# A change to a kernel

A Trainium2 kernel in Tile. Each change is traced through the code before it is run; then its result is given, and at the end why.

## The inputs

From the reference program:

~~~python
D_MODEL = 1024
BATCH = 1
SEQ = 512
DEPTH = 2
CHUNK = 64
N_A_LAYERS = DEPTH // 2
N_B_LAYERS = DEPTH - N_A_LAYERS
HEAD_DIM = 64
N_MIX_HEADS = (3 * D_MODEL // 4) // HEAD_DIM
D_MIX = N_MIX_HEADS * HEAD_DIM
N_MEM_HEADS = 4
D_MEMQ = D_MODEL - D_MIX
N_MEM = 256
LORA_W = 64
LORA_A = 64
LORA_V = 32
LORA_G = 128
LN_X_EPS = 64e-5
RMS_EPS = 1e-6
LEFT_CHUNKS = 8
BAND = (LEFT_CHUNKS + 1) * CHUNK
PAD_LEN = LEFT_CHUNKS * CHUNK
REL_CLIP = 256
REL_TABLE = CHUNK + REL_CLIP
D_FF = 256 * ((8 * D_MODEL // 3 + 255) // 256)
CONV_W = 3
kernel_name = 'hybrid_rwkv7_chunkattn_yoco_mem'
~~~

The reference program's inputs, by name, type and shape:

~~~text
x: float32 [1, 512, 1024]
mem: float32 [1, 256, 1024]
mem_norm: float32 [1024]
ln1: float32 [2, 1024]
ln2: float32 [2, 1024]
w_out: float32 [2, 1024, 1024]
w_mem_kv: float32 [2, 1024, 512]
ffn_in: float32 [2, 1024, 5632]
ffn_conv: float32 [2, 3, 2816]
ffn_conv_b: float32 [2, 2816]
ffn_out: float32 [2, 2816, 1024]
a_w_in: float32 [1, 1024, 2560]
a_mu_rkv: float32 [1, 3, 768]
a_mu_x: float32 [1, 3, 1024]
a_w0: float32 [1, 768]
a_w1: float32 [1, 1024, 64]
a_w2: float32 [1, 64, 768]
a_a0: float32 [1, 768]
a_a1: float32 [1, 1024, 64]
a_a2: float32 [1, 64, 768]
a_g1: float32 [1, 1024, 128]
a_g2: float32 [1, 128, 768]
a_k_k: float32 [1, 768]
a_k_a: float32 [1, 768]
a_r_k: float32 [1, 12, 64]
a_lnx_w: float32 [1, 768]
a_lnx_b: float32 [1, 768]
a_mu_v: float32 [0, 1024]
a_v0: float32 [0, 768]
a_v1: float32 [0, 1024, 32]
a_v2: float32 [0, 32, 768]
ln_kv: float32 [1024]
w_kv: float32 [1024, 1536]
b_w_in: float32 [1, 1024, 1024]
b_rel: float32 [1, 12, 320]
ln_f: float32 [1024]
~~~

## The kernel

This version passes the check below. Parts that the changes do not touch are left out, as marked.

~~~python
import math
from contextlib import ExitStack
import numpy as np
import concourse.bass as bass
import concourse.tile as tile
from concourse import mybir
from concourse._compat import with_exitstack
F32 = mybir.dt.float32
F32R = mybir.dt.float32r
AF = mybir.ActivationFunctionType
ALU = mybir.AluOpType
AX = mybir.AxisListType
I32 = mybir.dt.int32
PSUM = bass.MemoryType.PSUM
P = 128
S = 512
KD = 8
NPAIR = 6
NFF = 22
NMEM = 256
NCH = 8
RMS_EPS = 1e-6
LN_X_EPS = 64e-5
WIDE_K, WIDE_Y = (2, 3), (1, 2)
RS_K = 0.7232077432987396
RS_B, RS_C = -0.653698263378653, 0.8934251408618696
RS_D, RS_E = -3.069160394934084, 2.756275598910502
_VEC = [
# ... lines 29 to 37 left out
VOFF = {}
# ... lines 39 to 42 left out
NVEC = _o
_CST = [("ident", 128), ("ones_d", 2), ("blk1", 128), ("blkc", 128), ("hs1", 2), ("hsm", 2),
        ("m1", 128), ("i64", 64), ("x0", 128)]
COFF = {}
# ... lines 47 to 50 left out
NCST = _o
# ... lines 52 to 54 left out
    def put(name, a):
        o, n = COFF[name]
        c[:, o:o + n] = a
    i = np.arange(P)
    same = (i[:, None] // 64) == (i[None, :] // 64)
# ... lines 60 to 73 left out
def weave(gens, tc=None):
    live = [[g[0], float(g[1]), 0.0, 0.0, g[2] if len(g) > 2 else 0, None] for g in gens]
    now = 0.0
    while live:
        free = [e for e in live if e[5] is None or e[5]()]
        ready = [e for e in free if e[3] <= now]
        if not ready:
# ... lines 81 to 95 left out
        e[2] += cost
        e[3] = now + wait
W_AT = {"whi0": 0, "whi1": 32, "whi2": 0, "wlo0": 32, "wlo1": 0, "wlo2": 32}
W_NARROW = 16
@with_exitstack
def trunk_kernel(ctx, tc, A, out):
    nc = tc.nc
    PE, V, SC, GP = nc.tensor, nc.vector, nc.scalar, nc.gpsimd
    cp = ctx.enter_context(tc.tile_pool(name="cp", bufs=1))
    wp = ctx.enter_context(tc.tile_pool(name="wp", bufs=3))
    dp = ctx.enter_context(tc.tile_pool(name="dp", bufs=1, space=bass.MemoryType.DRAM))
    turns, held = {"whi": 0, "wlo": 0}, set()
    def wtile(name, dt=F32R, tag=None, at=None):
        if name in turns:
            n = turns[name]
            while (name, n) in held:
                n = (n + 1) % 3
            turns[name] = (n + 1) % 3
            tag = f"{name}{n}"
            at = W_AT[tag] if at is None else at
        else:
            at = at or 0
        t = wp.tile([P, 1056], dt, name=name, tag=tag or name, bufs=1 if name in turns else 2)
        return t[:, at:at + 1024]
    banks = {}
    def open_banks(stack, **n):
        for k, b in n.items():
            banks[k] = stack.enter_context(tc.tile_pool(name="ps" + k, bufs=b, space=PSUM))
    open_banks(ctx, D=2)
    cst = cp.tile([P, NCST], F32, name="cst")
    vec = cp.tile([P, NVEC + 28], F32, name="vec")[:, :NVEC]
    r1h = cp.tile([P, KD, S], F32R, name="r1h", tag="r1h")
    r1l = cp.tile([P, KD, S], F32R, name="r1l", tag="r1l")
    acc = cp.tile([P, S], F32, name="acc")
    rho = cp.tile([P, S], F32, name="rho")
    rc = cp.tile([P, 12], F32, name="rc")[:, :4]
    def C(name, lo=0, n=None):
        o, w = COFF[name]
        return cst[:, o + lo:o + lo + (w if n is None else n)]
    def Vc(name, i):
        return vec[:, VOFF[name][0] + i:VOFF[name][0] + i + 1]
    def ps_d(shape=(P, S)):
        return banks["D"].tile(list(shape), F32, name="psd", tag="psd")
    def ps_s(shape=(P, S)):
        return banks["S"].tile(list(shape), F32, name="pss", tag="pss")
    def ps_l(shape=(P, S)):
        return banks["L"].tile(list(shape), F32, name="psl", tag="psl")
    def ps_f():
        return banks["F"].tile([P, S], F32, name="psf", tag="psf")
    def ups():
        return ps_s((P, 8, 64))
    def open_tmp(stack, n):
        banks["tmp"] = stack.enter_context(tc.tile_pool(name="ep", bufs=n))
    def tmp(dt=F32, shape=(P, S)):
        return banks["tmp"].tile(list(shape), dt, name="tmp", tag="tmp")
    lo_on = [0]
    raw_at = [None]
    def split_w(raw, n, src=None, pin=lambda i: i, first=False, hold=False):
        hi = wtile("whi")
        lo = wtile("wlo")
        high = lambda: pin(SC.copy(hi[:, :n], raw))
        def low():
            if src is not None:
                pin(SC.activation(lo[:, :n], raw, AF.Copy, scale=-1.0))
                GP.dma_start(lo[:, :n], src, accum_op=ALU.add)
            else:
                pin(V.tensor_tensor(lo[:, :n], raw, hi[:, :n], op=ALU.subtract))
        first, second = (low, high) if first else (high, low)
        first()
        if hold:
            return hi, lo, second
        second()
        return hi, lo
    def raw_w(src, n=1024):
        raw = wtile("wraw", F32)
        raw_at[0] = nc.sync.dma_start(raw[:, :n], src)
        return raw[:, :n]
    def load_w(src, n=1024, lo=None):
        return split_w(raw_w(src, n), n, src if (lo_on[0] if lo is None else lo) else None)
    def mm3(ps, wh, wl, ah, al, start, stop):
        PE.matmul(ps, wh, ah, start=start, stop=False)
        PE.matmul(ps, wh, al, start=False, stop=False)
        PE.matmul(ps, wl, ah, start=False, stop=stop)
    K8 = list(range(8))
    KO = [0, 2, 4, 6, 1, 3, 5, 7]
    dense_at = [None]
    def behind_dense():
        return tc.issue_after(dense_at[0].ins)
    def dense(ps, units, act, order=None, start=True, stop=True):
        ks = [(w, j, k) for w, kk in units for j, k in enumerate(kk)]
        if order is not None:
            ks = [next(q for q in ks if q[2] == k) for k in order]
        for n, ((wh, wl), j, k) in enumerate(ks):
            ah, al = act(k)
            PE.matmul(ps, wh[:, j * P:(j + 1) * P], ah, start=start and n == 0, stop=False)
            dense_at[0] = PE.matmul(ps, wh[:, j * P:(j + 1) * P], al, start=False, stop=False)
            yield 432
        for n, ((wh, wl), j, k) in enumerate(ks):
            dense_at[0] = PE.matmul(ps, wl[:, j * P:(j + 1) * P], act(k)[0], start=False,
                                    stop=stop and n == len(ks) - 1)
            if n % 2 or n == len(ks) - 1:
                yield 432 if n % 2 else 216
    def run(g):
        for y in g:
            assert not callable(y) or y()
    def pair_of(h_, l_):
        return lambda k: (h_[:, k], l_[:, k])
    def split_to(h_, l_, src):
        SC.copy(h_, src)
        V.tensor_tensor(l_, src, h_, op=ALU.subtract)
    def rsqrt_small(pool, a, n, r=None):
        if r is None:
            r = pool.tile([P, 8], F32, name="rsq", tag="rsq")
        y, q, u = (pool.tile([P, 8], F32, name="rsq" + x, tag="rsq" + x) for x in "yqu")
# ... lines 210 to 218 left out
    def rsqrt_steps(pool, a, n):
        r = pool.tile([P, 8], F32, name="rsq", tag="rsq")
        q = pool.tile([P, 8], F32, name="rsq2", tag="rsq2")
        V.tensor_scalar(r[:, :n].bitcast(I32), a.bitcast(I32), -0.5, 1597463007.0, op0=ALU.mult, op1=ALU.add)
        for _ in range(3):
            V.tensor_tensor(q[:, :n], r[:, :n], r[:, :n], op=ALU.mult)
            V.scalar_tensor_tensor(q[:, :n], q[:, :n], -0.5, a, op0=ALU.mult, op1=ALU.mult)
            V.scalar_tensor_tensor(r[:, :n], q[:, :n], 1.5, r[:, :n], op0=ALU.add, op1=ALU.mult)
        return r
    def norm_tile(src, m, gain, h_, l_):
        if gain is not None and m == KD - 1:
            scaled_split(src, m, gain, h_, l_)
        sq = acc if m == 0 else tmp()
        SC.activation(sq[:], src, AF.Square)
        if m:
            V.tensor_tensor(acc[:], acc[:], sq[:], op=ALU.add)
        if gain is not None and m < KD - 1:
            scaled_split(src, m, gain, h_, l_)
    def scaled_split(src, m, gain, h_, l_):
        return (SC.activation(h_[:, m], src, AF.Copy, scale=Vc(gain, m)),
                V.scalar_tensor_tensor(l_[:, m], src, Vc(gain, m), h_[:, m], op0=ALU.mult, op1=ALU.subtract))
    norm_at = [None]
    na, nr = (cp.tile([P, 8], F32, name=n_) for n_ in ("na", "nr"))
    def norm_steps(acc_, rho_, n=4, rc_=None, tied=False, apart=False, into=(None, None), root=None):
# ... lines 243 to 248 left out
        a = into[0] or cp.tile([P, 8], F32, name="rha", tag="rha")
        V.tensor_scalar(a[:, :n], ps[:, 0:2 * n:2], RMS_EPS, None, op0=ALU.add)
        r = root(cp, a[:, :n], n) if root else rsqrt_small(cp, a[:, :n], n, into[1])
        if rc_ is not None:
            V.tensor_copy(rc_[:, :n], r[:, :n])
        yield n * 220, 4000
# ... lines 255 to 263 left out
    def norm_rho(*args):
        run(norm_steps(*args))
    def mem_attention(l, score, cost, dst, pr_tile, pt_tile):
        prs, pts = {}, {}
        def rows(f, hh):
            st = cp.tile([P, 16], F32, name="mst", tag="mst", bufs=2)
# ... lines 270 to 286 left out
        def turn(f, hh):
            for kt in range(2):
                ps = ps_s()
                for qt in range(4):
                    o = (qt % 2) * 256 + kt * P
                    PE.transpose(ps[:, qt * P:(qt + 1) * P], prs[f, hh, qt // 2][:, o:o + P], C("ident"))
                yield 430
                t_ = pts[f, hh, kt] = pt_tile(f, hh, kt)
                SC.copy(t_, ps[:])
        def values(f):
            pso = ps_s()
            for kt in range(2):
                for hh in range(2):
                    hs = slice(hh * 64, hh * 64 + 64)
                    PE.matmul(pso[hs, :], vm[l][:, kt, (f * 2 + hh) * 64:(f * 2 + hh + 1) * 64], pts[f, hh, kt],
                              start=kt == 0, stop=kt == 1)
            yield 1720
            dst(f, pso)
# ... lines 305 to 314 left out
    def mem_cost(score):
        return 2 * (2 * (2 * score + 2 * 430) + 1720)
    def out_ahead(l, act, order, n, pre):
        for m in range(n):
            w = load_w(A["w_out"][l, m])
            ps = ps_d()
            pre.append((w, ps))
            yield from dense(ps[:], [(w, K8)], act, order=order, stop=False)
    def out_proj(l, act, taken, xT, order, pre=(), done=()):
        for m in range(KD):
            if m < len(pre):
                w, ps = pre[m]
                run(dense(ps[:], [(w, K8)], act, order=[k for k in order if k not in done], start=False))
            else:
                w = load_w(A["w_out"][l, m])
                ps = ps_f() if m in (2, 3) else ps_d()
                run(dense(ps[:], [(w, K8)], act, order=order))
            V.tensor_tensor(xT[:, m], xT[:, m], ps[:], op=ALU.add)
            next(taken)
    T2, T3, T1, T4 = range(4)
    def ffn(l, hp, U, T, new_x, xT, after=None, tokens=None):
        (Uh, Ul), (Th, Tl) = U, T
        gain = f"ln2_{l}"
        sp = hp.tile([P, 7, S], F32, name="sp", tag="sp")
        hid32 = {j: sp[:, j] for j in range(7)}
        XU = lambda o, h: [tuple(t[:, 2 * k + o, h * 256:h * 256 + 256] for t in (Uh, Ul)) for k in range(4)]
        XT = lambda i: [tuple(t[:, 2 * k + i // 2, i % 2 * 256:i % 2 * 256 + 256] for t in (Th, Tl)) for k in range(4)]
        def prod(ps, w, x, late=False):
            (wh, wl), o, *ol = w
            ol = ol[0] if ol else o
            for ks in ((0, 1, 2), (3,)) if late else (range(4),):
                for k in ks:
                    for n in range(2):
                        PE.matmul(ps, wh[:, o + k * P:o + k * P + P], x[k][n], start=k == n == 0, stop=False)
                for k in ks:
                    PE.matmul(ps, wl[:, ol + k * P:ol + k * P + P], x[k][0], start=False, stop=k == 3)
        pinned = [True]
        def keep(ins):
            return tc.keep_in_program_order(ins) if pinned[0] else ins
        h1, h2 = slice(0, 256), slice(256, 512)
        G1, S2, G2, V2, S3, S1, V1 = range(7)
        S4 = V1
        class Seven:
            def __init__(self, j):
                self.j = j
            def load(self):
                self.raw = hp.tile([P, 7, S], F32, name="raw", tag="raw", bufs=2)
                self.second = A["ffn_in"][l, self.j].rearrange("a p s -> p a s")[:, :, S:2 * S]
                nc.sync.dma_start(self.raw[:, G2:V2 + 1], self.second)
                for o, a in ((V1, 1), (G1, 0)):
                    nc.sync.dma_start(self.raw[:, o], A["ffn_in"][l, self.j, a][:, 0:S])
            def pair(self, o):
                return self.raw[:, o:o + 2].rearrange("p a s -> p (a s)")
            def rest_apart(self):
                self.lows = [tmp(F32R) for _ in range(2)]
                for n, low in enumerate(self.lows):
                    SC.activation(low[:], self.raw[:, G2 + n], AF.Copy, scale=-1.0)
                    GP.dma_start(low[:], self.second[:, n], accum_op=ALU.add)
            def rest(self):
                self.low = wtile("wlv", tag="wraw", at=W_NARROW)
                keep(SC.activation(self.low[:], self.pair(G2), AF.Copy, scale=-1.0))
                GP.dma_start(self.low[:].rearrange("p (a s) -> p a s", a=2), self.second, accum_op=ALU.add)
            def sums(self):
                raw = self.raw
                keep(V.tensor_tensor(raw[:, S3:S1 + 1], raw[:, G1:V2 + 1:3],
                                     raw[:, V1:V1 + 1].to_broadcast([P, 2, S]), op=ALU.add))
            def sum2(self):
                raw = self.raw
                keep(V.tensor_tensor(raw[:, S2], raw[:, S1], raw[:, G1], op=ALU.add))
            def sum4(self):
                raw = self.raw
                keep(V.tensor_tensor(raw[:, S4], raw[:, S2], raw[:, G2], op=ALU.add))
            def sum4_apart(self):
                keep(SC.copy(self.raw[:, S4], self.raw[:, S2]))
                GP.dma_start(self.raw[:, S4], self.second[:, 0], accum_op=ALU.add)
            def high(self, what, n=1024):
                hi = wtile("whi", at=W_NARROW)
                keep(SC.copy(hi[:, :n], self.pair(what) if n > S else self.raw[:, what]))
                return hi
            def lower(self, what, hi, n=1024):
                lo = wtile("wlo", at=W_NARROW)
                keep(V.tensor_tensor(lo[:, :n], self.pair(what) if n > S else self.raw[:, what], hi[:, :n], op=ALU.subtract))
                return hi, lo
            def end1(self):
                g, f4 = self.g, self.f4
                keep(V.tensor_tensor(g[:], g[:], f4[:], op=ALU.add))
            def endr(self):
                keep(V.tensor_tensor(self.g[:], self.g[:], rho[:], op=ALU.mult))
            def endt(self):
                keep(SC.activation(x32[self.j % 2][:, 7], self.g[:], AF.Copy, scale=Vc(f"cw0_{l}", self.j)))
            def end3b(self):
                keep(V.scalar_tensor_tensor(self.c[:, 2:S], self.g[:, 0:S - 2], Vc(f"cw0_{l}", self.j), self.c[:, 2:S],
                                            op0=ALU.mult, op1=ALU.add))
            def endd(self):
                GP.dma_start(self.c[:, 2:S], x32[self.j % 2][:, 7, 0:S - 2], accum_op=ALU.add)
            def end2(self):
                keep(SC.activation(self.c[:], self.g[:], AF.Identity, scale=Vc(f"cw2_{l}", self.j), bias=Vc(f"cb_{l}", self.j)))
            def end3(self):
                c, g, j = self.c, self.g, self.j
                keep(V.scalar_tensor_tensor(c[:, 1:S], g[:, 0:S - 1], Vc(f"cw1_{l}", j), c[:, 1:S], op0=ALU.mult, op1=ALU.add))
            def end4(self):
                keep(SC.activation(self.c[:], self.c[:], AF.Gelu))
            def end5(self):
                keep(V.tensor_tensor(hid32[self.j], self.v[:], self.c[:], op=ALU.mult))
            def frame(self, prev2, prev, nxt, norm=None, ending=None):
                first = prev is None
                if nxt:
                    nxt.load()
                f1, f2, f3, self.f4 = (ps_f() for _ in range(4))
                g = self.g = tmp()
                prod(f1[:, h1], (self.gs, 0), XU(0, 0))
                if first:
                    hv = self.hv
                    self.h31 = self.high(S3)
                else:
                    hv = self.high(G2)
                keep(SC.copy(g[:, h1], f1[:, h1]))
                if first:
                    prod(self.f4[:, h1], ((hv, self.lows[0]), 0), XU(1, 0), True)
                if norm and not first:
                    run(norm)
                w31 = self.lower(S3, self.h31)
                if prev:
                    prev.end1()
                    prev.endr()
                prod(f2[:, h1], (self.gs, S), XT(T2), first)
                if first:
                    w4 = self.lower(S4, self.high(S4, S), S)
                if nxt and prev:
                    prev.end2()
                    prev.endt()
                elif prev:
                    next(ending)
                    next(ending)
                keep(V.tensor_tensor(g[:, h2], g[:, h1], f2[:, h1], op=ALU.subtract))
                if nxt and prev:
                    prev.end3()
                    prev.endd()
                if nxt:
                    nxt.sums()
                    nxt.sum2()
                    nxt.rest()
                    nxt.sum4_apart()
                if nxt and prev2:
                    prev2.end4()
                    prev2.end5()
                c = self.c = tmp()
                prod(f1[:, h2], (w31, 0), XT(T3))
                keep(V.tensor_tensor(c[:, h1], f1[:, h2], g[:, h2], op=ALU.subtract))
                if first:
                    next(norm)
                prod(f3[:, h2], (w31, S), XT(T1))
                if nxt:
                    nxt.gs = nxt.lower(G1, nxt.high(G1))
                else:
                    next(ending)
                if first:
                    next(norm)
                else:
                    w4 = self.lower(S4, self.high(S4, S), S)
                v = self.v = tmp()
                prod(f3[:, h1], ((hv, self.lows[1]), S, 0) if first else ((hv, self.low), S), XT(T4))
                keep(V.tensor_tensor(v[:].rearrange("p (a s) -> p a s", a=2), c[:, h1].unsqueeze(1).to_broadcast([P, 2, 256]),
                                     f3[:].rearrange("p (a s) -> p a s", a=2), op=ALU.add))
                keep(V.tensor_tensor(g[:, h2], g[:, h2], f3[:, h2], op=ALU.subtract))
                if nxt:
                    nxt.h31 = nxt.high(S3)
                else:
                    next(ending)
                if not first:
                    prod(self.f4[:, h1], ((hv, self.low), 0), XU(1, 0))
                prod(self.f4[:, h2], (w4, 0), XU(1, 1))
            def after_gate(self):
                self.end4()
                self.end5()
        def ending():
            j = NFF - 1
            last7 = made[j - 1]
            src = A["ffn_in"][l, j]
# ... lines 494 to 500 left out
            made[j - 3].end4()
            made[j - 3].end5()
            made[j - 2].end4()
            yield
# ... lines 505 to 510 left out
            last7.endr()
            made[j - 2].end5()
            wv = split_w(wv_raw, 1024, None, keep, hold=True)
            last7.end2()
# ... lines 515 to 524 left out
            tile21.end2()
            last7.end5()
            tile21.end3()
            tile21.end3b()
            tile21.end4()
            tile21.end5()
            yield
        BLOCK = {"g1": 0, "v1": 1, "g2": 2, "v2": 3}
        def fetch(raw, *names, add=False):
            for name in names:
                src = A["ffn_out7"][l, BLOCK[name]].rearrange("p (k s) -> p k s", k=7)
                for k in range(0, 7, 2):
                    ks = slice(k, min(k + 2, 7))
                    if add:
                        GP.dma_start(raw[:, ks], src[:, ks], accum_op=ALU.add)
                    else:
                        nc.sync.dma_start(raw[:, ks], src[:, ks])
                add = True
        def operand(t):
            return t[:, 0:7, h1], t[:, 0:7, h2]
        def two_parts(hl, src, pin=lambda i: i):
            n = src.shape[1]
            for ks in (slice(0, 4), slice(4, n)):
                pin(SC.copy(hl[0][:, ks], src[:, ks]))
                pin(V.tensor_tensor(hl[1][:, ks], src[:, ks], hl[0][:, ks], op=ALU.subtract))
        def chunk(raw, c, spare=False):
            n = 2 if c < 3 else 1
            s_ = raw[:, 2 * c:2 * c + n].rearrange("p k s -> p (k s)")
            if spare and c > 1:
                hi, lo = (t[:, 2 * c - 4:2 * c - 4 + n].rearrange("p k s -> p (k s)") for t in (Th, Tl))
            else:
                hi = wtile("whi")[:, :n * S]
                lo = wtile("wlo")[:, :n * S]
            SC.copy(hi, s_)
            V.tensor_tensor(lo, s_, hi, op=ALU.subtract)
            return hi, lo, n
        def rows(pss, act, k0, ch, first, last):
            hi, lo, n = ch
            for t, ps in pss:
                ts = slice(t * P, t * P + P)
                for i in range(n):
                    for a in act:
                        PE.matmul(ps[:], a[:, k0 + i, ts], hi[:, i * S:i * S + S],
                                  start=bool(first) and (first is True or t in first) and a is act[0] and i == 0, stop=False)
            for t, ps in pss:
                ts = slice(t * P, t * P + P)
                for i in range(n):
                    PE.matmul(ps[:], act[0][:, k0 + i, ts], lo[:, i * S:i * S + S], start=False, stop=bool(last) and t in last and i == n - 1)
        def seventh(pss, raw, act, first=True, last=True, read=None, side=()):
            pss, side = list(enumerate(pss)), iter(side)
            if read is None:
                for c in range(4):
                    rows(pss, act, 2 * c, chunk(raw, c), first and c == 0, (0, 1) if last and c == 3 else ())
                    next(side, id)(0)
                return
            chs = [chunk(raw, c, True) for c in range(4)]
            for p in pss:
                for c in range(4):
                    rows([p], act, 2 * c, chs[c], first and c == 0, (0, 1) if c == 3 else ())
                    next(side, id)(0)
                read(p[0])
        def plain(pss, half, cs, new, ends=(), order=(0, 1, 2, 3), side=(), at=None):
            side = iter(side)
            for c in cs:
                raw = raw_w(A["ffn_outp"][l, half, c])
                if at is not None:
                    at.append(raw_at[0])
                rows([(t, pss[t]) for t in order], (Th, Tl), 2 * c, (*split_w(raw, 1024), 2),
                     c == 0 and new, c == 3 and ends)
                next(side, id)(0)
        def out_by_seven():
            raw, rs = (hp.tile([P, 7, S], F32, name="raw", tag="raw", bufs=2) for _ in range(2))
# ... lines 597 to 602 left out
            def scaled(th, t, mh, src=None):
                o = blk(th, t, mh)
                SC.activation(o, o if src is None else src, AF.Copy, scale=sc(th, t))
            def closed(th, t, mh, ps):
                o = blk(th, t, mh)
                V.scalar_tensor_tensor(o, ps[:], sc(th, t), o, op0=ALU.mult, op1=ALU.add)
            pa, pb = ([ps_f() for _ in two] for _ in two)
            at = []
            plain(pa + pb, 0, range(3), (0, 1, 2, 3), at=at)
            with tc.issue_after(at[1].ins):
                fetch(raw, "g1")
            with tc.issue_after(at[2].ins):
                fetch(rs, "v1", "v2")
            two_parts(operand(Uh), hd(x0, h1))
# ... lines 617 to 632 left out
            plain(pa + pb, 0, (3,), (), ())
            seventh(pa, raw, operand(Uh), first=False)
            fetch(raw, "g1", "v1")
            for t in two:
# ... lines 637 to 656 left out
            for t in two:
# ... lines 658 to 660 left out
                scaled(0, t, 1)
            seventh(pb, rs, operand(Ul), first=False)
            fetch(rs, "v2")
            for t in two:
                closed(1, t, 0, pb[t])
            sl = hp.tile([P, 7, S], F32R, name="sl", tag="raw", bufs=2)
# ... lines 667 to 680 left out
            def read(t):
                closed(0, t, 1, pe[t])
                if tokens:
                    tokens.out(0, (t,), blk)
                else:
                    if t:
                        after.meanwhile()
                    after.turn(0, 1, blk, (t,))
            seventh(pe, rs, operand(sl), first=False, read=read,
                    side=() if tokens else [id, after.load, *side(1, 1), lambda _: after.post((4, 5, 6, 7), h2)])
            if not tokens:
# ... lines 692 to 695 left out
        for m in range(KD):
            yield
            x2[m % 2] = x_ = tmp()
            if m == 6:
                made[0].gs = made[0].lower(G1, made[0].high(G1))
            if m == 3:
                made[0].rest_apart()
            if m == 7:
                made[0].hv = made[0].high(G2)
            if m < KD - 1:
                norm_tile(xT[:, m], m, gain, Uh, Ul)
# ... lines 707 to 746 left out
    HS = (top, bot)
    actx = ExitStack()
    open_banks(actx, S=4, L=2)
    open_tmp(actx, 6)
    lp = actx.enter_context(tc.tile_pool(name="lp", bufs=1))
    kmT0 = lp.tile([P, 2, NMEM], F32, name="kmT0")
    vm0 = lp.tile([P, 2, 256], F32, name="vm0")
    vm = {0: vm0}
    kv1 = dp.tile([2, P, 2, 256], F32, name="kv1", tag="kv1")
    gsh = lp.tile([P, S], F32R, name="gsh")
    gsl = lp.tile([P, S], F32R, name="gsl")
    zw = lp.tile([P, S], F32R, name="zw")
    E = lp.tile([P, NCH, 65], F32, name="E")
    Tt3 = lp.tile([P, 3, NCH, 64], F32, name="Tt3")
    Tts = [Tt3[:, n_] for n_ in range(3)]
    om = lp.tile([P, 18], F32, name="om")
    blk1 = lp.tile([P, P], F32R, name="blk1")
    zs = lp.tile([P, S], F32R, name="zs")
    kneg = lp.tile([P, 6], F32, name="kneg")
    oka, kah = (lp.tile([P, 6], F32, name=n_) for n_ in ("oka", "kah"))
    aw0h = lp.tile([P, 12], F32, name="aw0h")
    Xs = [lp.tile([P, 8, 16], F32, name="Xs" + "ab"[n_]) for n_ in range(2)]
    kp = actx.enter_context(tc.tile_pool(name="kp", bufs=1))
    def kt_(name, shape=(P, S), bufs=None, dt=F32):
        if bufs is None:
            return kp.tile(list(shape), dt, name=name, tag=name)
        return kp.tile(list(shape), dt, name=name, tag=name, bufs=bufs)
    def flat(t, n):
        return t[:].rearrange("p a b c -> p (a b c)").rearrange("p (m s) -> p m s", m=n)
    def bc8(ap):
        return ap.unsqueeze(1).to_broadcast([P, 8, 64])
    def lora_load(idx):
        raw = wtile("wraw", F32)
        nc.sync.dma_start(raw[:], A["lora"][idx])
        return raw
# ... lines 782 to 784 left out
    xs += [flat(kt_("AR", (P, NCH, 2, 64), bufs=2), 2) for _ in range(2)]
    lraw = wtile("wraw", F32)
    for m in range(KD):
        nc.sync.dma_start(xs[m // 2][:, m % 2], A["xT"][:, m])
# ... lines 789 to 791 left out
    nc.sync.dma_start(vec[:, 24:], A["vec"][:, 24:])
    kraw = wtile("wraw", F32)
    nc.sync.dma_start(kraw[:], A["wA"][1])
    nc.sync.dma_start(cst, A["cst"])
# ... lines 796 to 806 left out
    mrc = lp.tile([P, 4], F32, name="mrc")
    def lora_split(idx, raw, parts=1):
        hi, lo = zip(*((wtile("whi"), wtile("wlo"))
                       for _ in range(2)))
        held.update((n_, (turns[n_] + 1 + i_) % 3) for n_ in turns for i_ in range(2))
        mraw = flat(kt_("KB", (P, NCH, 3, 64), bufs=2), 1)[:, 0, 0:1024]
        r3 = raw[:].rearrange("p (k f) -> p k f", k=8)
        m3 = mraw.rearrange("p (k f) -> p k f", k=8)
        n = 8 // parts
        for k in range(0, 8, n):
            s = slice(k * P, (k + n) * P)
            SC.copy(hi[0][:, s], raw[:, s])
            yield
            for nm, f0, f1 in ([("mux_w", 0, 64), ("mux_a", 64, 128)] if idx == 0 else [("mux_g", 0, 128)]):
                o = VOFF[nm][0] + k
                V.tensor_tensor(m3[:, k:k + n, f0:f1], r3[:, k:k + n, f0:f1],
                                vec[:, o:o + n].unsqueeze(2).to_broadcast([P, n, f1 - f0]), op=ALU.mult)
            SC.copy(hi[1][:, s], mraw[:, s])
            yield
        V.tensor_tensor(lo[0][:], raw[:], hi[0][:], op=ALU.subtract)
        V.tensor_tensor(lo[1][:], mraw, hi[1][:], op=ALU.subtract)
        yield list(zip(hi, lo))
    ls = lora_split(0, lraw, 2)
    for m in range(KD):
# ... lines 831 to 907 left out
    MEMKV_COST = 2 * (16 * 648 + 8 * 650) + 600
    def c3(ap):
        return ap.rearrange("p (c t) -> p c t", c=NCH)
# ... lines 911 to 926 left out
    rsc = lp.tile([P, 3], F32, name="rsc")
    for n_, v_ in enumerate((RS_B / 2, RS_D / 2, LN_X_EPS)):
        GP.memset(rsc[:, n_:n_ + 1], v_)
    def head_wide(src, fix, bank, tied=False):
        sq, hi, lo = tmp(), tmp(F32R), tmp(F32R)
        SC.activation(sq[:], src, AF.Square)
        split_to(hi[:], lo[:], sq[:])
        ps = bank()
        with behind_dense() if tied else ExitStack():
            PE.matmul(ps[:], blk1[:], hi[:], start=True, stop=False)
            PE.matmul(ps[:], blk1[:], lo[:], start=False, stop=True)
        a, y, sh = tmp(), tmp(), tmp()
# ... lines 939 to 948 left out
    U = [(c, h, HS[h], HS[1 - h]) for c in range(NCH) for h in range(2)]
    MC = 16 * 80
    d2s = [dp.tile([2, 8, 2, 4, NCH, 32], F32, name="d2" + "ab"[n_], tag="d2" + "ab"[n_]) for n_ in range(2)]
    def prepare(i, T):
        weight = lambda j: load_w(A["wA"][i * 3 + j], lo=i > 1 or (i == 1 and j == 2))
        if i:
            T["w"] = weight(1)
        wa = kt_("wa", (P, 2, P))
        for h in range(2):
            nc.sync.dma_start(wa[HS[h]], A["wa2"][i].rearrange("p (a f) -> p a f", a=2))
        wah = kt_("wah", (P, 2, P), dt=F32R)
        wal = kt_("wal", (P, 2, P), dt=F32R)
        split_to(wah[:], wal[:], wa[:])
        pz = ps_s()
# ... lines 963 to 972 left out
        SC.activation(th[:], pa[:], AF.Tanh, scale=0.5, bias=aw0h[:, i:i + 1])
        def proj(j, nm, nxt):
            w = T.pop("w")
            if nxt is not None:
                T["w"] = weight(nxt)
            ps = ps_d()
            yield from dense(ps[:], [(w, K8)], hact)
            p_ = tmp()
            V.tensor_tensor(p_[:], ps[:], rho[:], op=ALU.mult)
            d = kt_("v", bufs=2) if nm == "v" else kt_("krv", bufs=2)
            SC.activation(d[:], p_[:], AF.Copy, scale=om[:, j * 6 + i:j * 6 + i + 1])
            V.scalar_tensor_tensor(d[:, 1:S], p_[:, 0:S - 1], Vc("mu_" + nm, i), d[:, 1:S], op0=ALU.mult, op1=ALU.add)
            T[nm] = d
        dE = kt_("dE", (P, NCH), bufs=3)
        Ei = kt_("Ei")
        KB = kt_("KB", (P, NCH, 3, 64), bufs=2)
        AR = kt_("AR", (P, NCH, 2, 64), bufs=2)
# ... lines 990 to 993 left out
        def decay():
            cum = tmp()
            V.tensor_tensor_scan(cum[:], acc[:], sig[:], 0.0, op0=ALU.mult, op1=ALU.add)
            SC.activation(E[:, :, 1:65], c3(cum[:]), AF.Exp, scale=-math.exp(-0.5))
            SC.copy(dE[:], E[:, :, 64])
            SC.activation(Ei[:], cum[:], AF.Exp, scale=math.exp(-0.5))
            yield 0
        def keys():
# ... lines 1002 to 1025 left out
            d1 = dp.tile([2, 4, NCH, 16, 16], F32, name="d1", tag="d1", bufs=2)
# ... lines 1027 to 1084 left out
        n0 = 21 if i < NPAIR - 1 else 18
        at = {1: decay(), n0: kk, n0 + 3: kk, n0 + 6: kk, n0 + 8: bo}
        for n, y in enumerate(chain(proj(1, "k", 0), proj(0, "r", 2), proj(2, "v", None))):
            yield y
            if n + 1 in at:
                y = next(at[n + 1])
                if y:
                    yield y
# ... lines 1093 to 1096 left out
    PREP_COST = 24 * 648 + 860 + 700 + 430 + MC + 430
    def front(i, T, nxt=None):
        v, KB, AR, Tt, Lc, Tc = c3(T["v"][:]), T["KB"], T["AR"], T["Tt"], T["Lc"], T["Tc"]
        ML = kt_("ML", (P, 2, NCH, 192), bufs=2)
# ... lines 1101 to 1113 left out
        VT = kt_("VT", (P, 3, NCH, 64), bufs=2)
        def rows_kb():
            ps = [ups(), ups()]
            for c in range(8):
                for h in range(2):
                    PE.transpose(ps[h][:, c], KB[HS[h], c, 1 - h:3 - h].rearrange("p s t -> p (s t)"),
                                 cst[HS[h], I64:I64 + 64])
            for h in range(2):
                SC.copy(ML[:, h, :, 128:192], ps[h][:])
        def rows_av():
            ps = [ups(), ups()]
            for c in range(8):
                for h in range(2):
                    PE.matmul(ps[h][HS[h], c], AR[HS[h], c, 0], cst[HS[h], I64:I64 + 64], start=True, stop=True)
                for h in range(2):
                    PE.matmul(ps[h][HS[1 - h], c], v[HS[h], c], C("blkc", h * 64, 64)[HS[h]], start=True, stop=True)
            for h in range(2):
                SC.copy(VT[:, h], ps[h][:])
# ... lines 1132 to 1134 left out
        yield 800
        if nxt is not None:
            yield lambda: "scores" in nxt
        else:
            yield 0, 9000
        def tied():
            order = ExitStack()
            for ins in (dense_at[0],) if nxt is None else (nxt["keys"], *nxt["scores"]):
                order.enter_context(tc.issue_after(ins.ins))
            return order
        Tn = kt_("Tn", (P, NCH, 32))
        with tied():
            tn = V.transpose(Tn[:].rearrange("p c s -> p (c s)"), Tc[:].rearrange("p c s -> p (c s)"))
        if nxt is None:
            tc.keep_in_program_order(tn)
        ps = ps_s((P, 8, 16))
# ... lines 1151 to 1159 left out
        Y = kt_("Y", (P, NCH, 16))
        with tied():
            SC.copy(Y[:], ps[:])
            for u in range(4):
                rw = slice(u * 32, u * 32 + 32)
                tt = SC.copy(Tt[rw, :, u % 2 * 32:u % 2 * 32 + 32], Tc[rw])
                if nxt is None and u == 0:
                    tc.keep_in_program_order(tt)
        yield 200, 600
# ... lines 1169 to 1180 left out
    FRONT_COST = 2 * 1000 + 1000 + 3 * 800
    def own_tiles():
        return (kt_("W", (P, 8, 64)), kt_("MQ", (P, 8, 128)), kt_("X", (P, 8, 32)), kt_("Tl", (P, NCH, 32)),
                kt_("g2h", (P, P), dt=F32R), kt_("g2l", (P, P), dt=F32R), ps_l)
    def other_tiles():
        ar = kt_("AR", (P, NCH, 2, 64), bufs=2)[:].rearrange("p c s t -> p (c s t)")
        part = lambda o, n: ar[:, o:o + 8 * n].rearrange("p (c t) -> p c t", c=8)
        mq = kt_("KB", (P, NCH, 3, 64), bufs=2)[:].rearrange("p c s t -> p (c s t)")[:, 0:1024]
        mq = mq.rearrange("p (c t) -> p c t", c=8)
        g = kt_("Lr", (P, 2, P), dt=F32R)
        return part(0, 64), mq, part(512, 32), part(768, 32), g[:, 0], g[:, 1], ps_d
    def back(i, T, dst, tiles=own_tiles, go=None):
# ... lines 1193 to 1286 left out
    BACK_COST = 2 * 650 + 2 * MC + 4 * 1100 + 1700 + 6 * 150 + 7 * 150 + 700 + 1080
    mixd = dp.tile([4, P, S], F32, name="mixd", tag="mixd")
    def dst_mix(i, yc, pg):
        V.tensor_tensor(yc[:], yc[:], pg[:], op=ALU.mult)
        if i < 4:
            nc.sync.dma_start(mixd[i], yc[:])
        else:
            split_to(r1h[:, i], r1l[:, i], yc[:])
    def q_mem(src, act, qm):
        for f in range(2):
            w = load_w(src(f))
            ps = ps_d()
            yield from dense(ps[:], [(w, K8)], act)
            V.scalar_tensor_tensor(qm[f], ps[:], 0.125, rho[:], op0=ALU.mult, op1=ALU.mult)
    def dst_mem(f, pso):
        SC.copy(r1h[:, 6 + f], pso[:])
        V.tensor_tensor(r1l[:, 6 + f], pso[:], r1h[:, 6 + f], op=ALU.subtract)
    def flush_mix():
        for m in range(4):
            t_ = tmp()
            with tc.issue_after(Ts[NPAIR - 1]["sent"].ins):
                nc.sync.dma_start(t_[:], mixd[m])
            split_to(r1h[:, m], r1l[:, m], t_[:])
            yield 1
    def chain(*gs_):
        for g in gs_:
            yield from g
    def lora_one():
        with tc.issue_after(norm_at[0].ins):
            *_, lw_ = lora_split(1, lora_load(1))
        yield from lora_pair(1, *lw_)
        held.clear()
# ... lines 1319 to 1328 left out
    first = prepare(0, Ts[0])
# ... lines 1330 to 1361 left out
    def score_a(ps, f, hh, qc):
        PE.matmul(ps, qmA[f][HS[hh], qc], kmT0[HS[hh], f], start=True, stop=True)
# ... lines 1364 to 1366 left out
    def later(ns):
        yield 0, ns
    def told(g, n):
        yield from g
        over.add(n)
    def ahead():
        yield lambda: "mem" in over and "state" in Ts[NPAIR - 1]
        yield from out_ahead(0, act1, AHEAD, 2, pre)
    AHEAD = [0, 1, 2, 3, 4, 6, 7]
# ... lines 1376 to 1384 left out
    mid = ctx.enter_context(tc.tile_pool(name="mid", bufs=1))
    xT = mid.tile([P, KD, S], F32, name="xT")
    def new_r(i, r, dt):
        return (cp, mid)[r - 1].tile([P, KD, S], dt, name=f"r{r}" + "hl"[i], tag=f"r{r}" + "hl"[i])
# ... lines 1389 to 1393 left out
    open_banks(fctx, S=2, F=4)
    open_tmp(fctx, 6)
    hp = fctx.enter_context(tc.tile_pool(name="hpA", bufs=1))
    def new_t():
        return [hp.tile([P, KD, S], F32R, name="t" + u, tag="t" + u) for u in "hl"]
    class Back:
        def __init__(self):
            self.open = {}
        def turn(self, th, mh, blk, ts=(0, 1)):
            if 0 in ts:
                self.open[th, mh] = [ps_s((P, 2, 2, P)) for _ in range(2)]
            pss = self.open[th, mh]
            for t in ts:
                for i in range(4):
                    PE.transpose(pss[i // 2][:, i % 2, t], blk(th, t, mh)[:, i * P:i * P + P], C("ident"))
            if 1 in ts:
                for n in range(2):
                    x_ = xT[:, mh * 4 + n * 2:mh * 4 + n * 2 + 2, th * 256:th * 256 + 256]
                    V.tensor_tensor(x_, x_, pss[n][:].rearrange("p m t c -> p m (t c)"), op=ALU.add)
        def load(self, _):
            self.first = [load_w(A["wB"][i]) for i in range(2)]
        def meanwhile(self):
            self.pq = [ps_d() for _ in range(2)]
            run(dense(self.pq[0][:], [(self.first[0], K8)], act2, order=K8[0:4], stop=False))
        def begin(self):
            self.kv = [new_r(i, 1, F32R) for i in range(2)]
        def post(self, ms, ts):
            for gain, (h_, l_) in (("ln1_1", (r2h, r2l)), (None, (None, None)), ("ln_kv", self.kv)):
                for m in ms:
                    x_ = xT[:, m, ts]
                    if gain:
                        SC.activation(h_[:, m, ts], x_, AF.Copy, scale=Vc(gain, m))
                        V.scalar_tensor_tensor(l_[:, m, ts], x_, Vc(gain, m), h_[:, m, ts], op0=ALU.mult, op1=ALU.subtract)
                        continue
                    sq = acc if m == 0 else tmp()
                    SC.activation(sq[:, ts], x_, AF.Square)
                    if m:
                        V.tensor_tensor(acc[:, ts], acc[:, ts], sq[:, ts], op=ALU.add)
# ... lines 1432 to 1439 left out
    with ExitStack() as bctx:
        open_banks(bctx, S=6)
        open_tmp(bctx, 4)
        bp = bctx.enter_context(tc.tile_pool(name="bp", bufs=1))
        ap_ = bctx.enter_context(tc.tile_pool(name="ap", bufs=2))
        mixb = dp.tile([KD, P, S], F32, name="mixb", tag="mixb")
        kmT1, vm1 = (bp.tile([P, 2, 256], F32, name=n_) for n_ in ("kmT1", "vm1"))
# ... lines 1447 to 1449 left out
        def put_aside(m, src):
            t_ = tmp()
            SC.copy(t_[:], src)
            nc.sync.dma_start(mixb[m], t_[:])
        def take_back(*ms):
            for m in ms:
                yield lambda: (m if m < 4 else f"m{m - 6}") in done
                t_ = tmp()
                nc.sync.dma_start(t_[:], mixb[m])
                split_to(r2h[:, m], r2l[:, m], t_[:])
                yield 1
        done = set()
        LAG = 3
        UNITS = [0, 1, "m0", "m1", 2, 3, 4, 5]
        def after_unit(i, n):
            at = UNITS.index(i) - n
            return lambda: at < 0 or UNITS[at] in done
        def q_proj(i, T, unit=None):
            yield after_unit(i if unit is None else unit, 3)
            w = load_w(A["wB"][i])
            ps = ps_d()
            yield from dense(ps[:], [(w, K8)], act2)
            q_split(ps, T)
        def q_split(ps, T):
            q = tmp()
            V.scalar_tensor_tensor(q[:], ps[:], 0.125, rho[:], op0=ALU.mult, op1=ALU.mult)
            qs = ap_.tile([P, 2, S], F32R, name="qs", tag="qs", bufs=3)
            for h in range(2):
                SC.copy(qs[HS[h], h], q[HS[h]])
                V.tensor_tensor(qs[HS[1 - h], h], q[HS[h]], qs[HS[h], h], op=ALU.subtract)
            T["q"] = qs
        def k_proj(i, T, ps=None):
# ... lines 1482 to 1488 left out
            ks = ap_.tile([P, 2, S], F32R, name="ks", tag="ks")
            kl = ap_.tile([P, 2, S], F32R, name="kl", tag="kl")
# ... lines 1491 to 1497 left out
        def v_proj(g, wv=None):
            yield lambda: g < 2 or 2 * g - 3 in done
            vS[g] = ap_.tile([P, 4, 256], F32, name="vS", tag="vS")
# ... lines 1501 to 1514 left out
        def attention(i, T):
            yield lambda: "k" in T and i // 2 in vS
            qs, (ks, kl) = T["q"], T["k"]
            big = [ap_.tile([P, S], F32, name="big", tag="big", bufs=3) for hh in range(2)]
# ... lines 1519 to 1521 left out
            pts = [ap_.tile([P, 4, S], F32, name="ptT", tag="ptT", bufs=3) for hh in range(2)]
            sbs = {}
            def rows(hh, qt):
                n = (qt + 1) * P
                st = ap_.tile([P, 4], F32, name="st", tag="st", bufs=6)
# ... lines 1527 to 1531 left out
                sb = sbs[hh, qt] = ap_.tile([P, S], F32, name="sb", tag="sb", bufs=4)
# ... lines 1533 to 1537 left out
            def turn(hh, qt):
                n = (qt + 1) * P
                pst_ = ps_s()
                for kt in range(qt + 1):
                    PE.transpose(pst_[:, kt * P:(kt + 1) * P], sbs[hh, qt][:, kt * P:(kt + 1) * P], C("ident"))
                yield n * 0.85
                SC.copy(pts[hh][:, 0:qt + 1, qt * P:(qt + 1) * P], pst_[:, :n].rearrange("p (a b) -> p a b", b=P))
# ... lines 1545 to 1563 left out
        ATT_COST = 2 * 1280 * 1.7 + 2300
# ... lines 1565 to 1567 left out
        first, pq = back_.first, back_.pq
# ... lines 1569 to 1582 left out
        def pt_tile(f, hh, kt):
            if f not in ptB:
                ptB[f] = ap_.tile([P, 4, S], F32, name="ptT", tag="ptT", bufs=3)
            return ptB[f][:, hh * 2 + kt]
        Tm = [{}, {}]
        def mem_qk(f):
            yield from q_proj(6 + f, Tm[f], f"m{f}")
            yield after_unit(f"m{f}", 2)
            ks = ap_.tile([P, 2, S], F32R, name="ks", tag="ks")
            kl = ap_.tile([P, 2, S], F32R, name="kl", tag="kl")
            for h in range(2):
                SC.copy(ks[HS[h], h, :NMEM], kmT1[HS[h], f])
                SC.copy(ks[HS[1 - h], h, :NMEM], kmT1[HS[h], f])
                for rows_ in HS:
                    V.tensor_tensor(kl[rows_, h, :NMEM], kmT1[HS[h], f], ks[HS[h], h, :NMEM], op=ALU.subtract)
            Tm[f]["k"] = ks, kl
        def score_b(ps, f, hh, qc):
            ks, kl = Tm[f]["k"]
            PE.matmul(ps, Tm[f]["q"][:, hh, qc], ks[:, hh, :NMEM], start=True, stop=False)
            PE.matmul(ps, Tm[f]["q"][:, hh, qc], kl[:, hh, :NMEM], start=False, stop=True)
        def dst_memb(f, pso):
            put_aside(6 + f, pso[:])
            done.add(f"m{f}")
        def wait_for(c):
            yield c
        memB = mem_attention(1, score_b, 430, dst_memb,
                             lambda hh, q2: ap_.tile([P, S], F32, name="sb", tag="sb", bufs=4), pt_tile)
# ... lines 1610 to 1618 left out
    with ExitStack() as fctx:
        open_banks(fctx, S=2, F=4)
        open_tmp(fctx, 6)
        hp = fctx.enter_context(tc.tile_pool(name="hpB", bufs=1))
        class Tokens:
            def __init__(self):
                self.ss = cp.tile([P, 8], F32, name="ss")
            def load(self, raw):
                self.gain = raw[:, 0:2].rearrange("p k s -> p (k s)")
                nc.sync.dma_start(self.gain, A["lnf"])
            def rest(self, t, mh, o, op):
                ps = ps_s()
                for i in range(4):
                    PE.transpose(ps[:, i * P:i * P + P], xT[:, mh * 4 + i, t * P:t * P + P], C("ident"))
                if op is None:
                    SC.copy(o, ps[:])
                else:
                    V.tensor_tensor(o, o, ps[:], op=op)
            def square(self, th, t, mh, blk):
                sq = tmp()
                SC.activation(sq[:], blk(th, t, mh), AF.Square, scale=1 / 32,
                              accum_out=self.ss[:, 4 * mh + 2 * th + t:4 * mh + 2 * th + t + 1])
            def ready(self, th, t, blk):
                self.square(th, t, 0, blk)
                V.tensor_tensor(blk(th, t, 0), blk(th, t, 0), self.gain[:, 0:S], op=ALU.mult)
            def out(self, th, ts, blk):
# ... lines 1645 to 1648 left out
                a = cp.tile([P, 8], F32, name="fa", tag="fa")
# ... lines 1650 to 1661 left out
def _wtile(w, nf=P):
    nk = w.shape[0] // P
    nm = w.shape[1] // nf
    return np.ascontiguousarray(w.reshape(nk, P, nm, nf).transpose(2, 1, 0, 3).reshape(nm, P, nk * nf))
def _vtile(w):
    n = w.shape[1] // 256
    return np.ascontiguousarray(w.reshape(2, 4, P, n, 256).transpose(3, 0, 2, 1, 4).reshape(n, 2, P, 1024))
def _cols(v):
    return v.reshape(-1, P).T
def layout(i):
    g = {k: np.asarray(v) for k, v in i.items()}
    A = {}
# ... lines 1674 to 1708 left out
        tiles = lambda ks, h: w[list(ks), :, h].transpose(1, 0, 2).reshape(P, -1)
# ... lines 1710 to 1720 left out
def kernel(**inputs):
# ... lines 1722 to 1725 left out
    A = layout(inputs)
    nc = _bacc.Bacc("TRN2", target_bir_lowering=False, num_devices=1)
    arrays, aps = {}, {}
    for name, a in A.items():
        arrays[f"in_{name}_dram"] = a
        aps[name] = nc.dram_tensor(f"in_{name}_dram", a.shape, _mybir.dt.from_np(a.dtype), kind="ExternalInput").ap()
    out = nc.dram_tensor("out_0_dram", (S * KD * P,), F32, kind="ExternalOutput").ap()
# ... lines 1733 to 1738 left out
~~~

## The check

Each version is built for the chip and then run in the instruction-level simulator with its race detector on. The run must end, and the outputs must be finite and agree with the reference within bounds. A version can fail by a data race, a semaphore race, a deadlock, NaN or inf, wrong values, a read of memory that it has not written, or a refusal by the build. The simulator fills memory that was never written with NaN and refuses most reads of bytes that still belong to an earlier tile. Tile gives a tile its slot at its first write; tiles of one tag take their slots in the order in which the code first writes them, while other ready work may be reordered; a deadlock over slots is found when the kernel is built.

## Change 1, to the kernel above

~~~diff
--- before.py
+++ after.py
@@ -105,9 +105,9 @@
     wp = ctx.enter_context(tc.tile_pool(name="wp", bufs=3))
     dp = ctx.enter_context(tc.tile_pool(name="dp", bufs=1, space=bass.MemoryType.DRAM))
     turns, held = {"whi": 0, "wlo": 0}, set()
-    def wtile(name, dt=F32R, tag=None, at=None):
+    def wtile(name, dt=F32R, tag=None, at=None, slot=None):
         if name in turns:
-            n = turns[name]
+            n = turns[name] if slot is None else slot
             while (name, n) in held:
                 n = (n + 1) % 3
             turns[name] = (n + 1) % 3
@@ -354,6 +354,7 @@
         h1, h2 = slice(0, 256), slice(256, 512)
         G1, S2, G2, V2, S3, S1, V1 = range(7)
         S4 = V1
+        other = [2]
         class Seven:
             def __init__(self, j):
                 self.j = j
@@ -388,7 +389,11 @@
                 keep(SC.copy(self.raw[:, S4], self.raw[:, S2]))
                 GP.dma_start(self.raw[:, S4], self.second[:, 0], accum_op=ALU.add)
             def high(self, what, n=1024):
-                hi = wtile("whi", at=W_NARROW)
+                if what == G1:
+                    slot = 0
+                else:
+                    slot, other[0] = other[0], 3 - other[0]
+                hi = wtile("whi", at=W_NARROW, slot=slot)
                 keep(SC.copy(hi[:, :n], self.pair(what) if n > S else self.raw[:, what]))
                 return hi
             def lower(self, what, hi, n=1024):
@@ -426,6 +431,7 @@
                 if first:
                     hv = self.hv
                     self.h31 = self.high(S3)
+                    other[0] = 3 - other[0]
                 else:
                     hv = self.high(G2)
                 keep(SC.copy(g[:, h1], f1[:, h1]))
@@ -438,8 +444,6 @@
                     prev.end1()
                     prev.endr()
                 prod(f2[:, h1], (self.gs, S), XT(T2), first)
-                if first:
-                    w4 = self.lower(S4, self.high(S4, S), S)
                 if nxt and prev:
                     prev.end2()
                     prev.endt()
@@ -457,7 +461,6 @@
                     nxt.sum4_apart()
                 if nxt and prev2:
                     prev2.end4()
-                    prev2.end5()
                 c = self.c = tmp()
                 prod(f1[:, h2], (w31, 0), XT(T3))
                 keep(V.tensor_tensor(c[:, h1], f1[:, h2], g[:, h2], op=ALU.subtract))
@@ -468,15 +471,16 @@
                     nxt.gs = nxt.lower(G1, nxt.high(G1))
                 else:
                     next(ending)
+                w4 = self.lower(S4, self.high(S4, S), S)
                 if first:
                     next(norm)
-                else:
-                    w4 = self.lower(S4, self.high(S4, S), S)
                 v = self.v = tmp()
                 prod(f3[:, h1], ((hv, self.lows[1]), S, 0) if first else ((hv, self.low), S), XT(T4))
                 keep(V.tensor_tensor(v[:].rearrange("p (a s) -> p a s", a=2), c[:, h1].unsqueeze(1).to_broadcast([P, 2, 256]),
                                      f3[:].rearrange("p (a s) -> p a s", a=2), op=ALU.add))
                 keep(V.tensor_tensor(g[:, h2], g[:, h2], f3[:, h2], op=ALU.subtract))
+                if nxt and prev2:
+                    prev2.end5()
                 if nxt:
                     nxt.h31 = nxt.high(S3)
                 else:
~~~

### Trace

1. The diff, in order.
   - `wtile` gains `slot=None`, which replaces the starting value of `n` for "whi"/"wlo".
   - `other = [2]` is a new host-side list.
   - `Seven.high` passes slot 0 for G1, and alternates 2 and 1 for everything else (tags whi0, whi1, whi2, one buffer each).
   - `frame`, first trip: `other[0]` is flipped once after `self.high(S3)`.
   - The first trip's early `w4` is removed.
   - `prev2.end5()` is removed from beside `prev2.end4()`.
   - `w4` is written for every trip after the G1/ending branch, before the second `next(norm)`.
   - `prev2.end5()` returns after the writes of `v` and of `g[:, h2]`. It touches `hid32`, and `v` and `c` of tag "tmp".

2. Slots of the whi tags, first trips. Before frame 0, `made[0].high(G1)` takes 0. `made[0].high(G2)` takes 2, leaving `other` at 1.
   - Frame 0: S3 takes 1, `other` becomes 2, and the flip makes it 1. Next G1 takes 0, S4 takes 1, and next S3 takes 2, leaving `other` at 1.
   - Frame 1: G2 takes 1, next G1 takes 0, S4 takes 2, next S3 takes 1, leaving `other` at 2.
   - Frame 2: G2 takes 2, G1 0, S4 1, S3 2.
   Three alternating requests per frame swap the roles of 1 and 2 each trip, and frame 20 does the same with G2 and S4.

3. Does some reuse of a whi tag wait on a later instruction?
   - G1 on slot 0: the old `gs` is last read by `prod(f2[:, h1], (self.gs, S), XT(T2), first)`, which precedes `nxt.high(G1)`.
   - S4 on the slot of S3: the last reader is `prod(f3[:, h2], (w31, S), XT(T1))`, which also precedes.
   - G2 on the slot of the former S4: the last reader is the former frame's `prod(self.f4[:, h2], (w4, 0), XU(1, 1))`.
   - Next S3 on the slot of `hv`: in a later frame the reader `prod(self.f4[:, h1], ((hv, self.low), 0), XU(1, 0))` comes after the copy in the code. That reader is on TensorE and needs only `hv`, `self.low`, XU and bank f4, none of which comes from the S3 copy. The copy can wait on ScalarE while TensorE finishes.
   No cycle arises from the whi tags in the frames. The requests inside `ending` fall back on `turns`, and those lines are partly left out.

4. The wlo tags, which still rotate. Let `made[0]`'s G1 low be slot a.
   - Frame 0 now writes S3 at a+2 (`out_proj`'s `load_w` for m = 7 takes a+1), next G1 at a, S4 at a+1. The first `gs` low on a was last read by f2, which is earlier.
   - Frame 1: S3 at a+2, G1 at a, S4 at a+1. Each predecessor has been read by then: frame 0's f3, frame 1's own f2, frame 0's f4.
   The rotation has a period of three and closes at each trip.

5. Who writes the bytes of the moved first `w4`? It reads `raw[:, S4]` of `made[0]`, and later trips read the sum formed by `sum4_apart` one frame earlier. The lines that form S4 for `made[0]` are in a gap. Between the old place and the new one the printed lines write, of the two "raw" buffers, only `nxt.raw`, the other one, so the bytes stay as they were. Its only reader is `prod(self.f4[:, h2], (w4, 0), XU(1, 1))`, still later.

6. The moved `end5`: does it lengthen a life in "tmp"? The pool is opened with `open_tmp(fctx, 6)` for both FFNs, so there are six slots. A frame asks for three tiles, in the order `g`, `c`, `v`. Their last accesses are as follows, for frame t.
   - `g` of t-1: `end1`, `endr`, `end2`, `endt` and `end3`, all called as `prev` in frame t before `c = self.c = tmp()`. It can be released there.
   - `c` of t-1: rewritten by `end2` in frame t, and needed by `end4` and `end5` in frame t+1.
   - `v` of t-1: read by `end5` in frame t+1.
   - `c` and `v` of t-2: last accessed by `prev2.end5()` in frame t.

7. The count by hand for frame 2, the first with `prev2`. `g` of frame 0 was finished in frame 1, and the two `lows` tiles were finished in frame 0 by f4 and f3.
   - At the first write of `g2`, live are c0, v0, g1, c1, v1, and g2 is the sixth. It fits.
   - `prev.end3()` and `prev.endt()` finish g1. Live are c0, v0, c1, v1, g2.
   - `c2` is first written by `keep(V.tensor_tensor(c[:, h1], f1[:, h2], g[:, h2], op=ALU.subtract))`. It is the sixth and takes the slot of g1.
   - `v2` is first written by `keep(V.tensor_tensor(v[:]...`. Live are c0, v0, c1, v1, g2, c2: six of six. The seventh tile must wait.

8. Which of the six can be freed without `v2`?
   - g2 still has `keep(V.tensor_tensor(g[:, h2], g[:, h2], f3[:, h2], op=ALU.subtract))` in this frame, and frame 3's `end1` and later calls.
   - c2 awaits frame 3's `end2`.
   - c1 and v1 await frame 3's `end5`.
   - c0 and v0 await `prev2.end5()`, which the new code issues after the write of `v2`.
   So the earliest possible release is that of c0 and v0 by `end5`.

9. Can `end5` be moved ahead of the write of `v2`? Both go through `keep`, which is `tc.keep_in_program_order(ins)` while `pinned[0]` is true, as `pinned = [True]` sets it. Both are VectorE instructions, `end5` being `keep(V.tensor_tensor(hid32[self.j], self.v[:], self.c[:], op=ALU.mult))`. The Trainium skill states that VectorE's queue is strict FIFO, so one that waits holds those behind it. The pinned order is: write `v2`, subtract into `g2`, then `end5` of frame 0. The write of `v2` needs a slot that only `end5` frees, and `end5` stands behind it: a cycle. A later `pinned` change could lie in a gap, but the frames' own `keep` calls show no such switch.

10. The same count on the old order, as a control: `end5` stood before `c2`, so c0 and v0 were freed first. Live were then c1, v1, g2, and c2 and v2 made five. The old order fits, and six slots suffice only with `end5` ahead of `v`. A middle trip, t = 10, gives the same seven: c8, v8, c9, v9, g10, c10 and v10. Frame 19 is the last with `nxt` and does likewise. Frame 20 uses `ending` instead.

11. Weighing. The whi scheme, the wlo rotation and the moved `w4` all close on the printed lines. The "tmp" count does not: from frame 2 on, a seventh tile is requested before the pinned instruction that frees the oldest two. This holds on every schedule, and a deadlock over slots is found when the kernel is built, before any value is computed. The forecast is a deadlock. The remaining doubt is in the omitted lines of the frame loop that supply `prev2`.

Verdict before the run: it deadlocks (chance of passing: 5 in 100).

### Result

The version deadlocked.

~~~text
DeadlockException: Deadlock detected!
Tile tmp_5611 (needed by I-5624, InstTensorTensor from kernel.py::479) is waiting for a slot of tag 'tmp' (without tag= or offset=, a tile's tag is its name) of pool 'ep' (bufs=6); all of that tag's slots are held by tmp_5310, tmp_5362, tmp_5449, tmp_5483, tmp_5532, tmp_5577.
Tile psf_5659 (needed by I-5720, InstMatmult from kernel.py::348) is waiting for a slot of tag 'psf' (without tag= or offset=, a tile's tag is its name) of pool 'psF' (bufs=4); all of that tag's slots are held by psf_5530, psf_5531, psf_5657, psf_5658.
Tile raw_5782 (needed by I-5783, InstDMACopy from kernel.py::364) is waiting for a slot of tag 'raw' (without tag= or offset=, a tile's tag is its name) of pool 'hpA' (bufs=2); all of that tag's slots are held by raw_5524, raw_5653.
If the tiles on a line above must be live at the same time, raise bufs= for their tag or give some of them another tag.
  line 1737, in kernel: with _tile.TileContext(nc) as tc:
~~~

## Trying a fix

Steps 7 to 9 found it: tmp_5611, needed by I-5624 at line 479, is the seventh tile `v`, while six hold `bufs=6`. The psf and raw waits likely follow. `prev2.end5()` must precede the write of `v`; just before its request is the latest such place.

~~~diff
--- before.py
+++ after.py
@@ -475,4 +475,6 @@
                 if first:
                     next(norm)
+                if nxt and prev2:
+                    prev2.end5()
                 v = self.v = tmp()
                 prod(f3[:, h1], ((hv, self.lows[1]), S, 0) if first else ((hv, self.low), S), XT(T4))
@@ -480,6 +482,4 @@
                                      f3[:].rearrange("p (a s) -> p a s", a=2), op=ALU.add))
                 keep(V.tensor_tensor(g[:, h2], g[:, h2], f3[:, h2], op=ALU.subtract))
-                if nxt and prev2:
-                    prev2.end5()
                 if nxt:
                     nxt.h31 = nxt.high(S3)
~~~

The write of `c` makes exactly six live tiles, after `prev.end3()` and `prev.endt()` free the older `g`. `end5` then needs `end4`, which does not wait on `v`, and frees two tiles before `v` takes one. No spare slot remains at `c`. The larger risk is `ending`, whose partly omitted whi requests use `turns` beside the fixed slots of frame 20; the deadlock could have hidden a fault there. Chance of passing: 86 in 100.

The patched version passed the check.

The pass confirms that `end5` ahead of the write of `v` cures the fault and that no second one lay behind it; the patched version was not run on a chip. It gives up only the part of the delay that lay past the write of `v`: `end5` still comes later than it did before the change. "just before its request is the latest such place" is false: after `prod(f3[:, h1], ...)` is later and still precedes the write. Beside `prev2.end4()` is another place. The risk in `ending` was a guess at left-out lines.

## Why change 1 failed

Steps 7 to 9 hold. The rule comes from the code: `open_tmp(fctx, 6)` gives tag 'tmp' six slots, and `keep` pins both VectorE instructions in program order, so a write may not need a slot that only a later pinned reader frees. Before the change, `prev2.end5()` stood ahead of `c` and `v`, and at most five tiles were live once `v` was written.

The build stops while the instructions are being ordered, so no program exists and nothing reaches a chip.

The trace in hindsight. The forecast was right, and by the real cause. Steps 7 to 9 decided it, and they hold. Step 9 relied on the pin still being on, with a later switch possible in a gap; the deadlock bears that out. The driver that supplies `prev2` is left out, so frame 2 as the first such trip stays an inference. The failing build could not settle the whi and wlo closings of steps 3 and 4, nor the requests inside `ending`. The patched version keeps the whi scheme and the moved `w4` and passes the check, so these build and compute right values there.

To carry over. When a last reader in a pinned order is moved later, count the live tiles of its operands' tag at each first write it now follows. If the count passes bufs and only that reader can free a slot, the order is a cycle.
